# Scheduling mode of the whole program: which engines keep the order in which the code writes their instructions

A Trainium2 kernel in Tile, reviewed for correctness before it was run.

## The reference

~~~python
import math
import jax, jax.numpy as jnp
from jax import lax
import numpy as np
D_MODEL = 1024
BATCH = 1
SEQ = 256
DEPTH = 2
DEC_BATCH = 8
DEC_SEQ = 4
PAST_LEN = 2048
PAGE_SIZE = 128
N_MIXERS = 2
N_RET = (DEPTH + 1) // 2
N_GDN = DEPTH // 2
RET_HEADS = 4
RET_DK = D_MODEL // RET_HEADS
RET_DV = 2 * RET_DK
RET_QK_DIM = RET_HEADS * RET_DK
RET_V_DIM = RET_HEADS * RET_DV
RET_IN = 2 * RET_QK_DIM + 2 * RET_V_DIM
RET_CHUNK = 64
ROPE_BASE = 10000.0
GDN_K_HEADS = D_MODEL // 128
GDN_V_HEADS = 2 * GDN_K_HEADS
GDN_DK = 128
GDN_DV = 128
GDN_KEY_DIM = GDN_K_HEADS * GDN_DK
GDN_VAL_DIM = GDN_V_HEADS * GDN_DV
GDN_CONV_DIM = 2 * GDN_KEY_DIM + GDN_VAL_DIM
GDN_CONV_W = 4
GDN_IN = GDN_CONV_DIM + GDN_VAL_DIM + 2 * GDN_V_HEADS
GDN_CHUNK = 64
D_FF = 2816
FFN_CONV_W = 3
EPS = 1e-6
kernel_name = 'hybrid_retention_gdn_convffn_adaln_step'
def ada_rmsnorm(x, g, shift, scale):
    xf = x.astype(jnp.float32)
    xn = xf * lax.rsqrt(jnp.mean(xf * xf, axis=-1, keepdims=True) + EPS) * g.astype(jnp.float32)
    return (xn * (1.0 + scale[:, None, :]) + shift[:, None, :]).astype(x.dtype)
def causal_dwconv(x, buf, w):
    W = w.shape[0]
    T = x.shape[1]
    xp = jnp.concatenate([buf.astype(x.dtype), x], axis=1)
    out = sum(xp[:, i:i + T, :] * w[i].astype(x.dtype) for i in range(W))
    return out, xp[:, T:, :]
def rope(x, pos0):
    T, d = x.shape[2], x.shape[3]
    half = d // 2
    inv_freq = ROPE_BASE ** (-jnp.arange(half, dtype=jnp.float32) / half)
    pos = pos0 + jnp.arange(T, dtype=jnp.float32)
    ang = pos[:, None] * inv_freq[None, :]
    cos, sin = jnp.cos(ang), jnp.sin(ang)
    x1, x2 = x[..., :half], x[..., half:]
    return jnp.concatenate([x1 * cos - x2 * sin, x1 * sin + x2 * cos], axis=-1)
def l2norm(x):
    return x * lax.rsqrt(jnp.sum(x * x, axis=-1, keepdims=True) + EPS)
def to_chunks(a, N, C):
    B, H = a.shape[0], a.shape[1]
    return jnp.moveaxis(a.reshape((B, H, N, C) + a.shape[3:]), 2, 0)
def from_chunks(o):
    N, B, H, C, d = o.shape
    return jnp.moveaxis(o, 0, 2).reshape(B, H, N * C, d)
def retention_chunked(q, k, v, s0):
    B, H, T, dk = q.shape
    C = math.gcd(T, RET_CHUNK)
    N = T // C
    log_gamma = jnp.log(1.0 - 2.0 ** (-5.0 - jnp.arange(H, dtype=jnp.float32)))
    idx = jnp.arange(C, dtype=jnp.float32)
    diff = idx[:, None] - idx[None, :]
    causal = diff >= 0
    decay = jnp.where(causal[None], jnp.exp(jnp.where(causal, diff, 0.0)[None] * log_gamma[:, None, None]), 0.0)
    q_decay = jnp.exp((idx + 1.0)[None, :] * log_gamma[:, None])[None, :, :, None]
    k_decay = jnp.exp((C - 1.0 - idx)[None, :] * log_gamma[:, None])[None, :, :, None]
    chunk_decay = jnp.exp(C * log_gamma)[None, :, None, None]
    def step(S, inp):
        qc, kc, vc = inp
        intra = jnp.einsum('bhid,bhjd->bhij', qc, kc) * decay[None]
        o = jnp.einsum('bhij,bhjv->bhiv', intra, vc) + jnp.einsum('bhid,bhdv->bhiv', qc, S) * q_decay
        S = S * chunk_decay + jnp.einsum('bhjd,bhjv->bhdv', kc * k_decay, vc)
        return S, o
    S, o = lax.scan(step, s0, (to_chunks(q, N, C), to_chunks(k, N, C), to_chunks(v, N, C)))
    return from_chunks(o), S
def retention_mixer(h, pos0, s0, w_in, w_out):
    B, T, _ = h.shape
    proj = jnp.einsum('btd,de->bte', h, w_in).astype(jnp.float32)
    q = proj[..., :RET_QK_DIM]
    k = proj[..., RET_QK_DIM:2 * RET_QK_DIM]
    v = proj[..., 2 * RET_QK_DIM:2 * RET_QK_DIM + RET_V_DIM]
    g = proj[..., 2 * RET_QK_DIM + RET_V_DIM:]
    heads = lambda a, d: a.reshape(B, T, RET_HEADS, d).transpose(0, 2, 1, 3)
    q = rope(heads(q, RET_DK), pos0)
    k = rope(heads(k, RET_DK), pos0) * RET_DK ** -0.5
    v = heads(v, RET_DV)
    o, S = retention_chunked(q, k, v, s0.astype(jnp.float32))
    o = o * lax.rsqrt(jnp.mean(o * o, axis=-1, keepdims=True) + EPS)
    o = o.transpose(0, 2, 1, 3).reshape(B, T, RET_V_DIM) * jax.nn.silu(g)
    return jnp.einsum('bte,ed->btd', o.astype(h.dtype), w_out), S
def gated_delta_chunked(q, k, v, g, beta, s0):
    B, H, T, dk = q.shape
    dv = v.shape[-1]
    C = math.gcd(T, GDN_CHUNK)
    N = T // C
    idx = jnp.arange(C)
    tri_incl = idx[:, None] >= idx[None, :]
    tri_strict = idx[:, None] > idx[None, :]
    eye = jnp.eye(C, dtype=jnp.float32)
    def step(S, inp):
        qc, kc, vc, gc, bc = inp
        G = jnp.cumsum(gc, axis=-1)
        dG = G[..., :, None] - G[..., None, :]
        decay = jnp.exp(jnp.where(tri_incl, dG, -jnp.inf))
        kb = kc * bc[..., None]
        L = jnp.where(tri_strict, jnp.einsum('bhid,bhjd->bhij', kb, kc) * decay, 0.0)
        rhs = jnp.concatenate([vc * bc[..., None], kb * jnp.exp(G)[..., None]], axis=-1)
        sol = lax.linalg.triangular_solve(eye + L, rhs, left_side=True, lower=True, unit_diagonal=True)
        u, w = sol[..., :dv], sol[..., dv:]
        v_new = u - jnp.einsum('bhid,bhdv->bhiv', w, S)
        attn = jnp.einsum('bhid,bhjd->bhij', qc, kc) * decay
        o = jnp.einsum('bhid,bhdv->bhiv', qc * jnp.exp(G)[..., None], S) + jnp.einsum('bhij,bhjv->bhiv', attn, v_new)
        G_last = G[..., -1]
        S = S * jnp.exp(G_last)[..., None, None] + jnp.einsum('bhjd,bhjv->bhdv', kc * jnp.exp(G_last[..., None] - G)[..., None], v_new)
        return S, o
    S, o = lax.scan(step, s0, (to_chunks(q, N, C), to_chunks(k, N, C), to_chunks(v, N, C),
                               to_chunks(g, N, C), to_chunks(beta, N, C)))
    return from_chunks(o), S
def gdn_mixer(h, conv_buf, s0, w_in, w_conv, a_log, dt_bias, norm_w, w_out):
    B, T, _ = h.shape
    proj = jnp.einsum('btd,de->bte', h, w_in)
    mixed = proj[..., :GDN_CONV_DIM]
    z = proj[..., GDN_CONV_DIM:GDN_CONV_DIM + GDN_VAL_DIM]
    b = proj[..., GDN_CONV_DIM + GDN_VAL_DIM:GDN_CONV_DIM + GDN_VAL_DIM + GDN_V_HEADS]
    a = proj[..., GDN_CONV_DIM + GDN_VAL_DIM + GDN_V_HEADS:]
    conv, new_buf = causal_dwconv(mixed, conv_buf, w_conv)
    conv = jax.nn.silu(conv.astype(jnp.float32))
    q = conv[..., :GDN_KEY_DIM].reshape(B, T, GDN_K_HEADS, GDN_DK)
    k = conv[..., GDN_KEY_DIM:2 * GDN_KEY_DIM].reshape(B, T, GDN_K_HEADS, GDN_DK)
    v = conv[..., 2 * GDN_KEY_DIM:].reshape(B, T, GDN_V_HEADS, GDN_DV)
    rep = GDN_V_HEADS // GDN_K_HEADS
    q = jnp.repeat(l2norm(q), rep, axis=2) * GDN_DK ** -0.5
    k = jnp.repeat(l2norm(k), rep, axis=2)
    beta = jax.nn.sigmoid(b.astype(jnp.float32))
    g = -jnp.exp(a_log.astype(jnp.float32)) * jax.nn.softplus(a.astype(jnp.float32) + dt_bias.astype(jnp.float32))
    o, S = gated_delta_chunked(q.transpose(0, 2, 1, 3), k.transpose(0, 2, 1, 3), v.transpose(0, 2, 1, 3),
                               g.transpose(0, 2, 1), beta.transpose(0, 2, 1), s0.astype(jnp.float32))
    o = o.transpose(0, 2, 1, 3)
    zf = z.astype(jnp.float32).reshape(B, T, GDN_V_HEADS, GDN_DV)
    o = o * lax.rsqrt(jnp.mean(o * o, axis=-1, keepdims=True) + EPS) * norm_w.astype(jnp.float32) * jax.nn.silu(zf)
    out = jnp.einsum('bte,ed->btd', o.reshape(B, T, GDN_VAL_DIM).astype(h.dtype), w_out)
    return out, S, new_buf
def conv_ffn(h, buf, w_up, w_dw, b_dw, w_down):
    up = jnp.einsum('btd,df->btf', h, w_up)
    gate_br, val = up[..., :D_FF], up[..., D_FF:]
    conv, new_buf = causal_dwconv(gate_br, buf, w_dw)
    act = jax.nn.silu(conv + b_dw.astype(conv.dtype)) * val
    return jnp.einsum('btf,fd->btd', act, w_down), new_buf
def trunk(x, c, pos0, s_ret, s_gdn, s_gconv, s_fconv, p):
    cs = jax.nn.silu(c.astype(jnp.float32))
    new_ret, new_gdn, new_gconv, new_fconv = [], [], [], []
    for l in range(DEPTH):
        mod = cs @ p['w_ada'][l].astype(jnp.float32) + p['b_ada'][l].astype(jnp.float32)
        sh1, sc1, g1, sh2, sc2, g2 = jnp.split(mod, 6, axis=-1)
        h = ada_rmsnorm(x, p['norm_mix'][l], sh1, sc1)
        i = l // N_MIXERS
        if l % N_MIXERS == 0:
            out, S = retention_mixer(h, pos0, s_ret[i], p['w_ret_in'][i], p['w_ret_out'][i])
            new_ret.append(S.astype(s_ret.dtype))
        else:
            out, S, buf = gdn_mixer(h, s_gconv[i], s_gdn[i], p['w_gdn_in'][i], p['w_gdn_conv'][i],
                                    p['gdn_a_log'][i], p['gdn_dt_bias'][i], p['gdn_norm'][i], p['w_gdn_out'][i])
            new_gdn.append(S.astype(s_gdn.dtype))
            new_gconv.append(buf.astype(s_gconv.dtype))
        x = (x.astype(jnp.float32) + g1[:, None, :] * out.astype(jnp.float32)).astype(x.dtype)
        h = ada_rmsnorm(x, p['norm_ffn'][l], sh2, sc2)
        out, buf = conv_ffn(h, s_fconv[l], p['w_ffn_up'][l], p['w_ffn_dw'][l], p['b_ffn_dw'][l], p['w_ffn_down'][l])
        new_fconv.append(buf.astype(s_fconv.dtype))
        x = (x.astype(jnp.float32) + g2[:, None, :] * out.astype(jnp.float32)).astype(x.dtype)
    mod = cs @ p['w_ada_final'].astype(jnp.float32) + p['b_ada_final'].astype(jnp.float32)
    shf, scf = jnp.split(mod, 2, axis=-1)
    y = ada_rmsnorm(x, p['norm_final'], shf, scf)
    return y, jnp.stack(new_ret), jnp.stack(new_gdn), jnp.stack(new_gconv), jnp.stack(new_fconv)
def setup_inputs(seed: int = 0) -> dict:
    key = jax.random.key(seed)
    ks = jax.random.split(key, 32)
    f32 = jnp.float32
    nrm = lambda k, shape, s: s * jax.random.normal(k, shape, f32)
    inp = {}
    inp['x_prompt'] = nrm(ks[0], (BATCH, SEQ, D_MODEL), 1.0)
    inp['x_sample'] = nrm(ks[1], (DEC_BATCH, DEC_SEQ, D_MODEL), 1.0)
    inp['state_ret'] = nrm(ks[2], (N_RET, DEC_BATCH, RET_HEADS, RET_DK, RET_DV), 0.1)
    inp['state_gdn'] = nrm(ks[3], (N_GDN, DEC_BATCH, GDN_V_HEADS, GDN_DK, GDN_DV), 0.1)
    inp['state_gdn_conv'] = nrm(ks[4], (N_GDN, DEC_BATCH, GDN_CONV_W - 1, GDN_CONV_DIM), 1.0)
    inp['state_ffn_conv'] = nrm(ks[5], (DEPTH, DEC_BATCH, FFN_CONV_W - 1, D_FF), 1.0)
    inp['c_prompt'] = nrm(ks[6], (BATCH, D_MODEL), 1.0)
    inp['c_sample'] = nrm(ks[7], (DEC_BATCH, D_MODEL), 1.0)
    inp['w_ada'] = nrm(ks[8], (DEPTH, D_MODEL, 6 * D_MODEL), 0.5 * D_MODEL ** -0.5)
    inp['b_ada'] = nrm(ks[9], (DEPTH, 6 * D_MODEL), 0.02)
    inp['w_ada_final'] = nrm(ks[10], (D_MODEL, 2 * D_MODEL), 0.5 * D_MODEL ** -0.5)
    inp['b_ada_final'] = nrm(ks[11], (2 * D_MODEL,), 0.02)
    inp['norm_mix'] = 1.0 + nrm(ks[12], (DEPTH, D_MODEL), 0.02)
    inp['norm_ffn'] = 1.0 + nrm(ks[13], (DEPTH, D_MODEL), 0.02)
    inp['norm_final'] = 1.0 + nrm(ks[14], (D_MODEL,), 0.02)
    inp['w_ret_in'] = nrm(ks[15], (N_RET, D_MODEL, RET_IN), D_MODEL ** -0.5)
    inp['w_ret_out'] = nrm(ks[16], (N_RET, RET_V_DIM, D_MODEL), RET_V_DIM ** -0.5)
    inp['w_gdn_in'] = nrm(ks[17], (N_GDN, D_MODEL, GDN_IN), D_MODEL ** -0.5)
    inp['w_gdn_conv'] = nrm(ks[18], (N_GDN, GDN_CONV_W, GDN_CONV_DIM), GDN_CONV_W ** -0.5)
    inp['gdn_a_log'] = jnp.log(jax.random.uniform(ks[19], (N_GDN, GDN_V_HEADS), f32, 1.0, 16.0))
    dt = jnp.exp(jax.random.uniform(ks[20], (N_GDN, GDN_V_HEADS), f32, math.log(1e-3), math.log(1e-1)))
    inp['gdn_dt_bias'] = dt + jnp.log(-jnp.expm1(-dt))
    inp['gdn_norm'] = 1.0 + nrm(ks[21], (N_GDN, GDN_DV), 0.02)
    inp['w_gdn_out'] = nrm(ks[22], (N_GDN, GDN_VAL_DIM, D_MODEL), GDN_VAL_DIM ** -0.5)
    inp['w_ffn_up'] = nrm(ks[23], (DEPTH, D_MODEL, 2 * D_FF), D_MODEL ** -0.5)
    inp['w_ffn_dw'] = nrm(ks[24], (DEPTH, FFN_CONV_W, D_FF), FFN_CONV_W ** -0.5)
    inp['b_ffn_dw'] = nrm(ks[25], (DEPTH, D_FF), 0.02)
    inp['w_ffn_down'] = nrm(ks[26], (DEPTH, D_FF, D_MODEL), D_FF ** -0.5)
    return inp
def reference(x_prompt, x_sample, state_ret, state_gdn, state_gdn_conv, state_ffn_conv,
              c_prompt, c_sample, w_ada, b_ada, w_ada_final, b_ada_final,
              norm_mix, norm_ffn, norm_final, w_ret_in, w_ret_out,
              w_gdn_in, w_gdn_conv, gdn_a_log, gdn_dt_bias, gdn_norm, w_gdn_out,
              w_ffn_up, w_ffn_dw, b_ffn_dw, w_ffn_down):
    p = {'w_ada': w_ada, 'b_ada': b_ada, 'w_ada_final': w_ada_final, 'b_ada_final': b_ada_final,
         'norm_mix': norm_mix, 'norm_ffn': norm_ffn, 'norm_final': norm_final,
         'w_ret_in': w_ret_in, 'w_ret_out': w_ret_out,
         'w_gdn_in': w_gdn_in, 'w_gdn_conv': w_gdn_conv, 'gdn_a_log': gdn_a_log,
         'gdn_dt_bias': gdn_dt_bias, 'gdn_norm': gdn_norm, 'w_gdn_out': w_gdn_out,
         'w_ffn_up': w_ffn_up, 'w_ffn_dw': w_ffn_dw, 'b_ffn_dw': b_ffn_dw, 'w_ffn_down': w_ffn_down}
    z_ret = jnp.zeros((N_RET, BATCH, RET_HEADS, RET_DK, RET_DV), state_ret.dtype)
    z_gdn = jnp.zeros((N_GDN, BATCH, GDN_V_HEADS, GDN_DK, GDN_DV), state_gdn.dtype)
    z_gconv = jnp.zeros((N_GDN, BATCH, GDN_CONV_W - 1, GDN_CONV_DIM), state_gdn_conv.dtype)
    z_fconv = jnp.zeros((DEPTH, BATCH, FFN_CONV_W - 1, D_FF), state_ffn_conv.dtype)
    y_prompt, ret_p, gdn_p, gconv_p, fconv_p = trunk(x_prompt, c_prompt, 0, z_ret, z_gdn, z_gconv, z_fconv, p)
    y_sample, ret_s, gdn_s, gconv_s, fconv_s = trunk(x_sample, c_sample, PAST_LEN, state_ret, state_gdn,
                                                     state_gdn_conv, state_ffn_conv, p)
    return (y_prompt, y_sample, ret_p, gdn_p, gconv_p, fconv_p, ret_s, gdn_s, gconv_s, fconv_s)
_drawn_inputs = setup_inputs
def setup_inputs(seed=0):
    import zlib
    import numpy as np
    out = dict(_drawn_inputs(seed))
    spreads = {}
    factors = {'norm_ffn': 2.783,
     'norm_final': 8.523,
     'gdn_norm': 31.543,
     'b_ffn_dw': 8.0,
     'b_ada_final': 2.82}
    for name, (base, spread) in spreads.items():
        noise = np.random.default_rng([zlib.crc32(name.encode()), seed]).standard_normal(out[name].shape)
        drawn = base * np.exp(spread * noise) if base else spread * noise
        out[name] = __import__('jax').numpy.asarray(drawn.astype(out[name].dtype))
    for name, factor in factors.items():
        out[name] = (out[name] * factor).astype(out[name].dtype)
    return out
~~~

## The kernel before

This version deadlocked:

~~~text
DeadlockException: Deadlock detected!
Tile whi_899 (needed by I-901, InstTensorCopy from kernel.py::364) is waiting for a slot of tag 'whi' (without tag= or offset=, a tile's tag is its name) of pool 'weights' (bufs=3); all of that tag's slots are held by whi_674, whi_732, whi_814.
Tile more1_1019 (needed by I-1020, InstDMACopy from kernel.py::351) is waiting for a slot of tag 'more1' (without tag= or offset=, a tile's tag is its name) of pool 'ret_const' (bufs=3); all of that tag's slots are held by more1_638, more1_672, more1_730.
Tile pU0011_828 (needed by I-829, InstMatmult from kernel.py::793) is waiting for a slot of tag 's' of pool 'ps' (bufs=1); all of that tag's slots are held by pg02_818.
Tile km05_846 (needed by I-847, InstActivation from kernel.py::769) is waiting for a slot of tag 'km' of pool 'ret' (bufs=4); all of that tag's slots are held by km01_750, km02_752, km03_754, km04_844.
Tile raw_895 (needed by I-896, InstDMACopy from kernel.py::351) is waiting for a slot of tag 'raw' (without tag= or offset=, a tile's tag is its name) of pool 'weights' (bufs=4); all of that tag's slots are held by raw_808, raw_810, raw_812, raw_893.
Tile S101_1438 (needed by I-1439, InstDMACopy from kernel.py::761) is waiting for a slot of tag 'S' of pool 'ret' (bufs=4); all of that tag's slots are held by S001_746, S010_778, S011_780, S100_1436.
If the tiles on a line above must be live at the same time, raise bufs= for their tag or give some of them another tag.
[cut]
~~~

Parts that the change does not touch are left out, as marked.

~~~python
from contextlib import ExitStack
import numpy as np
import concourse.bass as bass
from concourse import mybir
F32 = mybir.dt.float32
F32R = mybir.dt.float32r
I32 = mybir.dt.int32
AF = mybir.ActivationFunctionType
ALU = mybir.AluOpType
AX = mybir.AxisListType
PSUM = bass.MemoryType.PSUM
P = 128
DM = 1024
KT = DM // P
TP, NB, TD = 256, 8, 4
TS = NB * TD
T = TP + TS
EPS = 1e-6
RH, RDK, RDV = 4, 256, 512
KH, VH = 8, 16
FF = 2816
FT = FF // P
HALF_TOK = (0, 128, T - 128)
RSQRT_MAGIC = 0x5F3759DF
QUANTUM = 6
INVERSE_STEPS = 12
DECAYS = 1
GDN_ORDER = [(s[0], int(s[1])) for s in "K0 V0 K1 A0 Z0 V1 K2 Z1 V2 K3 D0 V3 Z2 D1 D2 Z3 D3".split()]
N_ADA = sum(c == "A" for c, _ in GDN_ORDER)
PAIR_STEPS = (2,2,2,1)
STATE_STEPS = 1
CONV_STEPS = 3
RAW_RET = 3
S_BUFS = 4
ADA_EARLY = 4
RAW_FFN = 12
# ... lines 37 to 39 left out
FILL = ((5, F0), (8, F1), (F1 + N_ADA, F2))
FILLS0 = 5
FILLS1 = 6
FILLS = (FILLS0, FILLS1, 99)
AHEAD = 2
CST_AT = 4
TASKS = ("gdn_solves", "gdn_inverses", "gdn_scores_all", "gdn_samples_all", "gdn_decays_all")
DECAY_STEPS = 3
SCORE_STEPS = 2
GVT = 2
GROUP = 2
RAW = 4
BIG_C = 4
PA_TAGS = ("sa","sa")
LEVEL_STEPS = 3
LEVEL_TAG = "e"
GATE_STEPS = 3
SOLVE_STEPS = 1
SAMPLE_STEPS = 3
OUT_STEPS = 1
SQ_ADD = 5
QK_STEPS = 5
ROOT_STEPS = 4
V_STEPS = 2
ADA_TAG = "c"
UPD_BUFS = 3
UPD_STEPS = 6
GDN_TAGS = ["mm"]
RET_TAGS = ["mm", "c", "mm", "s"]
EARLY = 3
LATE = 1
FREE = 1
RAW_START = 8
LOOK = 2
T288 = 4
AHEAD_AT = 3
def shape_constants():
    c = {}
    f8, f4 = np.float64, np.float32
    c["ident"] = np.eye(P)
    half = RDK // 2
    inv = (10000.0 ** (-np.arange(half, dtype=f8) / half)).astype(f4)
    pos = np.concatenate([np.arange(TP), 2048 + np.arange(TS) // NB]).astype(f4)
    ang = (inv[:, None].astype(f4) * pos[None, :]).astype(f4).astype(f8)
    c["cos"], c["sin"] = np.cos(ang), np.sin(ang)
    gamma = 1.0 - 2.0 ** (-5.0 - np.arange(RH, dtype=f8))
    i = np.arange(TP)
    kscale = RDK**-0.5
    dec = np.zeros((P, RH, 3 * P))
    for h in range(RH):
        d = i[None, :] - np.arange(P)[:, None]
        m = np.where(d >= 0, gamma[h] ** np.maximum(d, 0), 0.0) * kscale
        dec[:, h, :TP], dec[:, h, TP:] = m, m[:, :P]
    c["rdec"] = dec.reshape(P, -1)
    kd = np.zeros((P, 2, RH))
    for jt in range(2):
        kd[:, jt, :] = gamma[None, :] ** (TP - 1 - (jt * P + np.arange(P)))[:, None] * kscale
    c["rkdec"] = kd.reshape(P, -1)
    tok = np.arange(P) % TS
    tt, bb = tok // NB, tok % NB
    c["rkdecs"] = gamma[None, :] ** (TD - 1 - tt)[:, None] * kscale
    ms = np.zeros((P, RH, TS))
    t32, b32 = np.arange(TS) // NB, np.arange(TS) % NB
    for h in range(RH):
        d = t32[None, :] - tt[:, None]
        ms[:TS, h, :] = (np.where((d >= 0) & (bb[:, None] == b32[None, :]), gamma[h] ** (-1.0 - tt[:, None]), 0.0) * kscale)[:TS]
    c["rmask"] = ms.reshape(P, -1)
    sel = np.zeros((P, RH, TS))
    for h in range(RH):
        sel[:, h, :] = (tok[:, None] == np.arange(TS)[None, :]) * gamma[h] ** (t32 + 1.0)[None, :]
    c["rsel"] = sel.reshape(P, -1)
    c["bmask"] = np.broadcast_to((np.arange(NB)[:, None] == b32[None, :]).reshape(1, -1), (P, NB * TS))
    c["pmask"] = (bb[:, None] == np.arange(NB)[None, :]).astype(f8)
    part = np.arange(P) // TS
    sign = np.zeros((P, 4))
    klo, vlo = part >= 2, part % 2 == 1
    sign[:, 0], sign[:, 1] = klo, 1 - 2 * klo
    sign[:, 2], sign[:, 3] = vlo, 1 - 2 * vlo
    c["sign"] = sign
    r = np.arange(P)
    c["after"] = r[:, None] > r[None, :]
    c["upto"] = r[:, None] <= r[None, :]
    c["not_upto"] = np.tile(np.where(c["upto"], 0.0, -65536.0), (1, 2))
    same = (r[:, None] // TS == r[None, :] // TS) & (bb[:, None] == bb[None, :])
    c["safter"] = same & (tt[:, None] > tt[None, :])
    c["supto"] = same & (tt[:, None] <= tt[None, :])
    c["sbefore"] = same & (tt[:, None] < tt[None, :])
    c["hvmask"] = part[:, None] == np.arange(4)[None, :]
    cols4 = np.zeros((P, 32, 8))
    for p in range(P):
        for j in range(8):
            cols4[p, 8 * (p // 32) + j, j] = 1.0
    c["unit"] = cols4.reshape(P, -1)
    sets = {
        "cst": ["ident"],
        "cst_b": ["bmask", "pmask", "sign"],
        "cst_a": ["cos", "sin"],
        "cst_r": ["rdec", "rkdec", "rkdecs", "rmask", "rsel"],
        "cst_g": ["upto", "safter", "supto", "sbefore", "hvmask"],
    }
    sets["unit"], sets["not_upto"] = ["unit"], ["not_upto", "after"]
    offs, arrays = {}, {}
    for name, keys in sets.items():
        o = 0
        for k in keys:
            offs[k] = (name, o, c[k].shape[1])
            o += c[k].shape[1]
        arrays[name] = np.ascontiguousarray(np.concatenate([c[k].astype(f8).astype(f4) for k in keys], 1))
    return offs, arrays
PRM = {"prm": ["bada", "norms"], "prm_b": ["gnorm", "wgc", "wfd0", "wfd1", "bfd0", "bfd1"]}
def fm(v):
    return np.ascontiguousarray(v).reshape(-1, P).T
def blocks_in(w, cols):
    k = w.shape[0] // P
    w = w.reshape(k, P, w.shape[1])
    return np.stack([w[:, :, c : c + P].transpose(1, 0, 2).reshape(P, k * P) for c in cols])
def blocks_out(w):
    out = []
    k0 = 0
    while k0 < w.shape[0]:
        n = min(4, (w.shape[0] - k0) // P)
        c = 1024 // n
        g = w[k0 : k0 + n * P].reshape(n, P, DM)
        for q in range(DM // c):
            out.append(g[:, :, q * c : (q + 1) * c].transpose(1, 0, 2).reshape(P, n * c))
        k0 += n * P
    return np.stack(out)
def lay_out(inp):
    d = {}
    xs = inp["x_sample"].transpose(1, 0, 2).reshape(TS, DM)
    x = np.concatenate([inp["x_prompt"][0], xs], 0)
    d["x"] = x.T.reshape(KT, P, T).transpose(1, 0, 2)
    cc = np.zeros((32, DM), np.float32)
    cc[0], cc[1:9] = inp["c_prompt"][0], inp["c_sample"]
    d["c"] = cc.T.reshape(KT, P, 32).transpose(1, 0, 2)
    wa = np.concatenate([inp["w_ada"][0], inp["w_ada"][1], inp["w_ada_final"]], 1)
    wa[:, : 2 * DM] = wa[:, : 2 * DM].reshape(DM, 2, 2, 512)[:, ::-1].transpose(0, 2, 1, 3).reshape(DM, 2 * DM)
    d["wada"] = wa.reshape(KT, P, 14, 1024).transpose(2, 0, 1, 3).reshape(14 * KT, P, 1024)
    parts = {
        "bada": fm(np.concatenate([inp["b_ada"].reshape(-1), inp["b_ada_final"]])),
        "norms": fm(np.concatenate([inp["norm_mix"][0], inp["norm_ffn"][0], inp["norm_mix"][1], inp["norm_ffn"][1], inp["norm_final"]])),
        "gnorm": fm(inp["gdn_norm"]),
        "wgc": fm(inp["w_gdn_conv"]),
        "wfd0": fm(inp["w_ffn_dw"][0]),
        "wfd1": fm(inp["w_ffn_dw"][1]),
        "bfd0": fm(inp["b_ffn_dw"][0]),
        "bfd1": fm(inp["b_ffn_dw"][1]),
    }
    offs = {}
    for name, keys in PRM.items():
        o = 0
        for k in keys:
            offs[k] = (name, o, parts[k].shape[1])
            o += parts[k].shape[1]
        d[name] = np.concatenate([parts[k] for k in keys], 1)
    cols = []
    for h in range(RH):
        cols += [h * 256, h * 256 + 128, 1024 + h * 256, 1024 + h * 256 + 128]
        cols += [2048 + h * 512 + m * 128 for m in range(4)]
        cols += [4096 + h * 512 + m * 128 for m in range(4)]
    d["wri"] = blocks_in(inp["w_ret_in"][0], cols)
    d["wro"] = blocks_out(inp["w_ret_out"][0])
    g = inp["w_gdn_in"][0]
    cols = []
    for q in range(4):
        cols += [1024 + q * 256, 1024 + q * 256 + 128, q * 256, q * 256 + 128]
        cols += [2048 + q * 512 + m * 128 for m in range(4)]
        cols += [4096 + q * 512 + m * 128 for m in range(4)]
    d["wgi"] = blocks_in(g, cols)
    d["wba"] = g[:, 6144:].reshape(KT, P, 32).transpose(1, 0, 2).reshape(1, P, KT * 32)
    d["wgo"] = blocks_out(inp["w_gdn_out"][0])
    for l in range(2):
        cols = []
        for m in range(FT):
            cols += [m * 128, FF + m * 128]
        d[f"wu{l}"] = blocks_in(inp["w_ffn_up"][l], cols)
        d[f"wd{l}"] = blocks_out(inp["w_ffn_down"][l])
        d[f"fcs{l}"] = inp["state_ffn_conv"][l].transpose(2, 1, 0).reshape(FT, P, 2 * NB).transpose(1, 0, 2)
    d["gcs"] = inp["state_gdn_conv"][0].transpose(2, 1, 0).reshape(32, P, 3 * NB).transpose(1, 0, 2)[:, GDN_TILES].reshape(P, 4, 8, 3 * NB)
    d["sr"] = inp["state_ret"][0]
    d["sg"] = inp["state_gdn"][0].reshape(NB, 4, 4, P, P).transpose(1, 3, 0, 2, 4)
    d["alog"] = np.broadcast_to(inp["gdn_a_log"], (P, VH))
    d["dtb"] = np.broadcast_to(inp["gdn_dt_bias"], (P, VH))
    d.update(shape_constants()[1])
    return {k: np.ascontiguousarray(v) for k, v in d.items()}, offs
GDN_TILES = np.concatenate([[8 + 2 * g, 9 + 2 * g, 2 * g, 2 * g + 1] + [16 + 4 * g + m for m in range(4)] for g in range(4)])
OUTS = {
    "y": (P, KT, T),
    "rp": (RH, RDK, RDV),
    "gp": (4, P, 4, P),
    "gcp": (P, 32, 3),
    "gcs_o": (P, 4, 8, 3 * NB),
    "fcp0": (P, FT, 2),
    "fcp1": (P, FT, 2),
    "fcs0_o": (P, FT, 2 * NB),
    "fcs1_o": (P, FT, 2 * NB),
    "rs": (NB, RH, RDK, RDV),
    "gs": (4, P, NB, 4, P),
}
def lay_back(o):
    y = o["y"].transpose(1, 0, 2).reshape(DM, T).T
    y_p = y[None, :TP]
    y_s = y[TP:].reshape(TD, NB, DM).transpose(1, 0, 2)
    ret_p = o["rp"][None, None]
    gdn_p = o["gp"].transpose(0, 2, 1, 3).reshape(1, 1, VH, P, P)
    gcp = np.empty_like(o["gcp"])
    gcp[:, GDN_TILES] = o["gcp"]
    gc_p = gcp.transpose(2, 1, 0).reshape(1, 1, 3, 4096)
    gcs = np.empty((P, 32, 3 * NB), np.float32)
    gcs[:, GDN_TILES] = o["gcs_o"].reshape(P, 32, 3 * NB)
    fc_p = np.stack([o[f"fcp{l}"].transpose(2, 1, 0).reshape(1, 2, FF) for l in range(2)])
    ret_s = o["rs"][None]
    gdn_s = o["gs"].transpose(2, 0, 3, 1, 4).reshape(1, NB, VH, P, P)
    gc_s = gcs.reshape(P, 32, 3, NB).transpose(3, 2, 1, 0).reshape(1, NB, 3, 4096)
    fc_s = np.stack([o[f"fcs{l}_o"].reshape(P, FT, 2, NB).transpose(3, 2, 1, 0).reshape(NB, 2, FF) for l in range(2)])
    return tuple(np.ascontiguousarray(v) for v in (y_p, y_s, ret_p, gdn_p, gc_p, fc_p, ret_s, gdn_s, gc_s, fc_s))
class Program:
    def __init__(self, ctx, tc, A, prm_offs, upto=99):
        self.ctx, self.tc, self.nc, self.A = ctx, tc, tc.nc, A
        self.upto = upto
        self.prm_offs = prm_offs
        self.cst_offs = shape_constants()[0]
        with tc.manual_schedule(engines={mybir.EngineType.PE}), ExitStack() as self.ctx:
            self.build()
    def pool(self, ctx, name, bufs=1, space=None):
        kw = {"space": space} if space else {}
        return ctx.enter_context(self.tc.tile_pool(name=name, bufs=bufs, **kw))
    def plan_weights(self):
        A = self.A
        ada = lambda ch: [("ada", ch, k, A["wada"][ch * KT + k]) for k in range(KT)]
        wl = lambda name, i0, n: [("w", name, 0, A[name][i]) for i in range(i0, i0 + n)]
        def mix(main, extra, first=2):
            step = (len(main) - first - 1) * GROUP / max(1, len(extra))
            out, e = [], 0
            for i, m in enumerate(main):
                out.append(m)
                while e * GROUP < len(extra) and i >= first + e * step:
                    out += extra[e * GROUP : (e + 1) * GROUP]
                    e += 1
            return out + extra[e * GROUP :]
        second, step = ada(1), -(-KT // (EARLY - LATE))
        plan = [ada(0)]
        for i in range(EARLY):
            plan[0] += wl("wri", i, 1) + second[i * step : (i + 1) * step]
        ret = []
        for h in range(RH):
            ret += wl("wri", 12 * h, 12)
            if h:
                ret += wl("wro", 4 * (h - 1), 4)
        ret += wl("wro", 12, 4)
        fill = [sum((ada(ch) for ch in range(*r)), []) for r in FILL]
        plan.append(mix(ret[EARLY:], ada(2) + ada(3) + ada(4)) + fill[0])
        for l in range(2):
            f = []
            for g in range(6):
                f += wl(f"wu{l}", 8 * g, 8 if g < 5 else 4)
                if g:
                    f += wl(f"wd{l}", 4 * (g - 1), 4)
            f += wl(f"wd{l}", 20, 2)
            early = sum((ada(ch) for ch in ((range(FILL[0][1], FILL[1][0]), range(FILL[2][1], 14))[l])), [])
            plan.append(mix(f, early) + (fill[1] if l == 0 else []))
            if l == 0:
                f = wl("wba", 0, 1)
                first = {"K": 0, "V": 4, "Z": 8}
                chunk, more = F1, []
                for c, g in GDN_ORDER:
                    if c == "A":
                        more = ada(chunk)
                        chunk += 1
                        continue
                    w = wl("wgo", 4 * g, 4) if c == "D" else wl("wgi", 12 * g + first[c], 4)
                    for i, b in enumerate(w):
                        f += more[2 * i : 2 * i + 2] + [b]
                    more = []
                plan.append(f + fill[2])
        self.plan = [(*b, ph) for ph, part in enumerate(plan) for b in part]
        order, n = [], 0
        for ph, part in enumerate(plan):
            idx = list(range(n, n + len(part)))
            n += len(part)
            head = idx[:AHEAD] if ph > 1 else []
            order = order[: len(order) - (len(fill[ph - 2]) - AHEAD_AT if head else 0)] + head + (order[len(order) - (len(fill[ph - 2]) - AHEAD_AT) :] if head else []) + idx[len(head) :]
        self.order = order
        self.to_prep = [i for i, b in enumerate(self.plan) if b[0] == "w"]
        self.n_dma = self.n_prep = self.n_use = 0
        self.raw, self.split = {}, {}
        self.extra, self.held = {}, {"raw": 0}
        self.ada_todo = [i for i, b in enumerate(self.plan) if b[0] == "ada"]
    def more_raw(self, pool, phase, n):
        self.extra[phase] = pool, n
        self.held[f"more{phase}"] = 0
    def load_raw(self, phase, n):
        pool, bufs = self.extra.get(phase, (None, 0))
        tag = f"more{phase}"
        if not bufs or self.held[tag] == bufs:
            pool, tag, bufs = self.wp, "raw", RAW
            if self.held[tag] == bufs:
                return None
        self.held[tag] += 1
        return tag, pool.tile([P, 1024], F32, tag=tag, name=tag, bufs=bufs)[:, :n]
    def pop_raw(self, n):
        tag, r = self.raw.pop(n)
        self.held[tag] -= 1
        return r
    def load(self):
        while self.n_dma < len(self.plan):
            n = self.order[self.n_dma]
            ap = self.plan[n][3]
            r = self.load_raw(self.plan[n][4], ap.shape[-1])
            if r is None:
                break
            self.nc.sync.dma_start(r[1], ap)
            self.raw[n] = r
            self.n_dma += 1
    def advance(self):
        nc = self.nc
        self.load()
        while self.to_prep and len(self.split) < LOOK and self.to_prep[0] in self.raw and (not self.hold or self.plan[self.to_prep[0]][4] == 0):
            n = self.to_prep.pop(0)
            r = self.pop_raw(n)
            c = r.shape[-1]
            pool, bufs = (self.extra[0][0], EARLY) if self.plan[n][4] == 0 else (self.wp, 3)
            hi = pool.tile([P, 1024], F32R, tag="whi", name="whi", bufs=bufs)
            lo = pool.tile([P, 1024], F32R, tag="wlo", name="wlo", bufs=bufs)
            nc.scalar.copy(hi[:, :c], r)
            nc.vector.tensor_tensor(lo[:, :c], r, hi[:, :c].bitcast(F32), ALU.subtract)
            self.split[n] = (hi[:, :c], lo[:, :c])
    def ada_due(self, most=999):
        while most and self.n_use < len(self.plan) and self.plan[self.n_use][0] == "ada":
            n = self.n_use
            self.n_use += 1
            if n == self.ada_todo[0]:
                most -= 1
                self.advance()
                self.ada_next()
    def ada_next(self):
        n = self.ada_todo.pop(0)
        _, ch, k = self.plan[n][:3]
        self.ada_step(ch, k, self.pop_raw(n))
    def ada_early(self, most):
        while most and self.ada_todo and self.ada_todo[0] in self.raw:
            most -= 1
            self.ada_next()
    def weights(self, name):
        self.ada_due()
        assert self.plan[self.n_use][1] == name, (self.plan[self.n_use][:3], name)
        self.advance()
        w = self.split.pop(self.n_use)
        self.n_use += 1
        self.advance()
        return w
    def ada_step(self, ch, k, r):
        nc = self.nc
        if k == 0:
            self.adaP = self.aux("adaP", self.ada_tag)
        rv = r.rearrange("p (c g f) -> p c g f", c=2, g=4)
        for g in range(4):
            nc.tensor.matmul(
                self.adaP[32 * g : 32 * g + 32, 0:256], lhsT=self.cs[:, k, :], rhs=rv[:, :, g, :],
                start=(k == 0), stop=(k == KT - 1), skip_group_check=True,
            )
        if k == KT - 1:
            ev = self.tmp.tile([P, T], F32, tag="t288", name="adaev", bufs=T288)[:, 0:256]
            nc.scalar.copy(ev, self.adaP[:, 0:256])
            pt = self.aux("adaT")
            for c in range(2):
                nc.tensor.transpose(pt[:, c * P : (c + 1) * P], ev[:, c * P : (c + 1) * P], self.ident)
            pt = pt[:, 0:256].rearrange("p (m r) -> p m r", r=32)[:, :, 0:9]
            for m, m0, n in ((0, 8 + 4 * ch, 4), (4, 4 * ch, 4)) if ch < 2 else ((0, 8 * ch, 8),):
                bias = self.prm("bada")[:, m0 : m0 + n].unsqueeze(2).to_broadcast([P, n, 9])
                nc.vector.tensor_tensor(self.mod[:, m0 : m0 + n, :], pt[:, m : m + n], bias, ALU.add)
    def spawn(self, gen):
        self.side.append(gen)
        return gen
    def step(self, gen):
        self.busy = True
        try:
            next(gen)
        except StopIteration:
            self.side.remove(gen)
        self.busy = False
    def tick(self):
        if not self.busy:
            self.clock += 1
            for gen in list(self.side):
                self.step(gen)
    def wait(self, d, key):
        while key not in d:
            self.tick()
    def pause(self, n):
        for _ in range(n):
            yield
    def lag(self, d, key, n):
        while key not in d or self.clock < d[key] + n:
            yield
    BANKS = {"mm": 2, "a": 1, "b": 2, "c": 1, "e": 1, "s": 1}
    def aux(self, name, tag="b"):
        return self.ps.tile([P, 512], F32, tag=tag, name=name, bufs=self.BANKS[tag])
    def mmt(self, name):
        self.n_mm += 1
        return self.aux(name, self.mm_tags[self.n_mm % len(self.mm_tags)])
    def prm(self, k):
        name, o, n = self.prm_offs[k]
        return self.cst_t[name][:, o : o + n]
    def cst(self, k):
        name, o, n = self.cst_offs[k]
        return self.cst_t[name][:, o : o + n]
    def load_cst(self, pool, name, eng, after=None):
        t = self.cst_t[name] = pool.tile([P, self.A[name].shape[1]], F32, tag=name, name=name)
        if after is not None:
            self.nc.gpsimd.tensor_copy(t[:, 0:1], after)
        eng.dma_start(t, self.A[name])
    def product(self, out, w, kts, c0, m, xs, k0=0, k1=None):
        hi, lo = w
        xh, xl = xs
        k1 = k1 or kts
        seq = [(a, b, k) for a, b in ((hi, xh), (hi, xl), (lo, xh)) for k in range(k0, k1)]
        for i, (a, b, k) in enumerate(seq):
            av = a.rearrange("p (k c) -> p k c", k=kts)
            self.nc.tensor.matmul(
                out, lhsT=av[:, k, c0 : c0 + m], rhs=b[:, k, :], start=(k0 == 0 and i == 0), stop=(k1 == kts and i == len(seq) - 1)
            )
            if (i + 1) % QUANTUM == 0:
                self.tick()
    def rsqrt(self, out, src, scale, eps, name):
        nc = self.nc
        sh = list(src.shape)
        tl = lambda t, dt=F32: self.tmp.tile(sh, dt, tag=f"rs{t}{sh[-1]}", name=f"rs{t}_{name}", bufs=2)
# ... lines 468 to 474 left out
    def token_rsqrt(self, ssum, scale, name):
# ... lines 476 to 480 left out
        r = self.tmp.tile([P, 3], F32, tag="tr", name=f"tr_{name}", bufs=2)
# ... lines 482 to 489 left out
    def now(self, gen):
        while True:
            try:
                next(gen)
            except StopIteration as e:
                return e.value
    def split_x(self, hi, lo, src, pool_lo=True):
# ... lines 497 to 503 left out
    def squares(self, m, end=False):
        nc = self.nc
        if m == 0:
            s = self.tmp.tile([P, T], F32, tag="ssum", name="ssum", bufs=1)
            self.ssum = [s]
        else:
            s = self.tmp.tile([P, T], F32, tag="t288", name="sq", bufs=T288)
# ... lines 511 to 515 left out
    def modulated(self, norm, sh, sc, name, hi, lo=None, rb=None, m0=0, m1=KT):
        nc = self.nc
        n, ms = m1 - m0, slice(m0, m1)
        am = self.tmp.tile([P, KT, 9], F32, tag="am", name=f"am_{name}", bufs=2)[:, 0:n]
# ... lines 520 to 526 left out
        hs = self.tmp.tile([P, T], F32, tag="t288", name=f"hs_{name}", bufs=T288)[:, : n * TS].rearrange("p (m t) -> p m t", m=n)
# ... lines 528 to 540 left out
        for i in range(n):
            m = m0 + i
            h = self.tmp.tile([P, T], F32, tag="t288", name=f"h_{name}", bufs=T288)[:, :TP]
# ... lines 544 to 548 left out
    def h_tiles(self, name):
        return tuple(self.hp.tile([P, KT, T], F32R, tag=t, name=f"{t}_{name}") for t in ("hh", "hl"))
# ... lines 551 to 592 left out
    def down(self, wn, acts, kts, gate, last):
        nc = self.nc
        per = 2 if kts == 4 else 4
        for q in range(8 // per):
            w = self.weights(wn)
            for j in range(per):
# ... lines 599 to 604 left out
                t = self.tmp.tile([P, TD, NB], F32, tag="dt", name="dt", bufs=2)
# ... lines 606 to 618 left out
    def retention(self, hs, after):
        nc, A = self.nc, self.A
        with ExitStack() as ctx:
            rp = self.rp = self.pool(ctx, "ret")
            ap = self.pool(ctx, "ract", bufs=1)
            pend = None
            for h in range(RH):
                last = h == RH - 1
                qk = rp.tile([P, 2, 2, T], F32, tag="qk", name=f"qk{h}", bufs=1)
                for s in range(2):
                    p1 = self.proj(hs, f"p1{h}{s}", "wri")
                    p2 = self.proj(hs, f"p2{h}{s}", "wri")
                    t = [rp.tile([P, T], F32, tag=f"rt{i}", name=f"rt{i}", bufs=1) for i in range(4)]
# ... lines 632 to 639 left out
                vT = rp.tile([P, 4, T], F32, tag="vT", name=f"vT{h}", bufs=1)
                vq = rp.tile([P, 4, 4, TS], F32, tag="vq", name=f"vq{h}", bufs=1)
# ... lines 642 to 646 left out
                sg = rp.tile([P, 4, T], F32, tag="sg", name=f"sg{h}", bufs=1)
# ... lines 648 to 654 left out
                ah = ap.tile([P, 4, T], F32R, tag="ah", name=f"ah{h}")
                al = ap.tile([P, 4, T], F32R, tag="al", name=f"al{h}")
# ... lines 657 to 664 left out
    def ret_attention(self, h, d):
        nc, A, rp = self.nc, self.A, self.rp
        q, k = d["qk"][:, 0], d["qk"][:, 1]
        mk = lambda sh, dt: rp.tile(sh, dt, tag=f"st{dt}{sh[-1]}", name="st", bufs=1)
# ... lines 669 to 673 left out
        at = rp.tile([P, 3 * P], F32, tag="at", name=f"at{h}", bufs=1)
        nc.vector.tensor_tensor(at, pA[:, 0:384], self.cst("rdec")[:, h * 384 : (h + 1) * 384], ALU.mult)
        kq = rp.tile([P, 2, 4, TS], F32, tag="kq", name=f"kq{h}", bufs=1)
        qm = rp.tile([P, 2, NB, TS], F32, tag="qm", name=f"qm{h}", bufs=1)
# ... lines 678 to 687 left out
        kt = rp.tile([P, 2, RDK], F32, tag="kt", name=f"kt{h}", bufs=1)
# ... lines 689 to 697 left out
        ats = rp.tile([P, TS], F32, tag="ats", name=f"ats{h}", bufs=1)
        nc.vector.tensor_tensor(ats, pR[:, RDK : RDK + TS], self.cst("rmask")[:, h * TS : (h + 1) * TS], ALU.mult)
        kr = rp.tile([P, RDK], F32, tag="kr", name=f"kr{h}", bufs=1)
        nc.scalar.activation(kr, pR[:, 0:RDK], AF.Copy, scale=self.cst("rkdecs")[:, h : h + 1])
        kst = rp.tile([P, RDK], F32R, tag="kst", name=f"kst{h}", bufs=1)
# ... lines 703 to 707 left out
        vt = rp.tile([P, 2, RDV], F32, tag="vt", name=f"vt{h}", bufs=1)
# ... lines 709 to 718 left out
        vr = rp.tile([P, RDV], F32, tag="vr", name=f"vr{h}", bufs=1)
        nc.scalar.copy(vr, pW)
        vst = rp.tile([P, RDV], F32R, tag="vst", name=f"vst{h}", bufs=1)
# ... lines 722 to 727 left out
        oT = rp.tile([P, 4, T], F32, tag="oT", name=f"oT{h}", bufs=1)
        ss = rp.tile([P, T], F32, tag="oss", name=f"oss{h}", bufs=1)
        for m in range(4):
# ... lines 731 to 736 left out
            sq = rp.tile([P, T], F32, tag="osq", name=f"osq{h}", bufs=2) if m else ss
# ... lines 738 to 745 left out
        for c in range(2):
# ... lines 747 to 750 left out
            so = rp.tile([P, RDV], F32, tag="so", name=f"so{h}{c}", bufs=1)
            nc.scalar.copy(so, pS)
            nc.gpsimd.dma_start(A["rp"][h, c * P : (c + 1) * P, :], so)
    def ret_states(self, h, d, qm, kst, vst, ats, vr):
        nc, A, rp = self.nc, self.A, self.rp
        gamma4 = float((1.0 - 2.0 ** (-5.0 - h)) ** TD)
        S = {}
        def load(bb):
            for c in range(2):
                S[bb, c] = rp.tile([P, 4, RDV], F32, tag="S", name=f"S{h}{bb}{c}", bufs=S_BUFS)
# ... lines 761 to 763 left out
        for bb in range(2):
            kms = []
            for g in range(4):
                b = 4 * bb + g
                km = rp.tile([P, RDK], F32R, tag="km", name=f"km{h}{b}", bufs=4)
# ... lines 769 to 778 left out
            if bb:
# ... lines 780 to 782 left out
                o4 = rp.tile([P, RDV], F32, tag="o4", name=f"o4{h}", bufs=1)
# ... lines 784 to 795 left out
    def ffn(self, l, hs, gate, after):
        nc, A = self.nc, self.A
        with ExitStack() as ctx:
            fp = self.pool(ctx, f"ffn{l}")
            ap = self.pool(ctx, f"fact{l}", bufs=2)
            self.mm_tags = ["mm", "c", "mm", "s"]
            self.more_raw(fp, 2 + 2 * l, RAW_FFN)
            if l:
                self.spawn(self.gdn_states(fp))
            halo = fp.tile([P, FT, 2 * NB + TS], F32, tag="halo", name="fhalo")
            nc.sync.dma_start(halo[:, :, 0 : 2 * NB], A[f"fcs{l}"])
            tail = fp.tile([P, FT, 2], F32, tag="tail", name="ftail")
            wd, bd = self.prm(f"wfd{l}"), self.prm(f"bfd{l}")
            pend = None
            for g in range(6):
                n = 4 if g < 5 else 2
                ah = ap.tile([P, 4, T], F32R, tag="ah", name=f"fah{l}{g}")
                al = ap.tile([P, 4, T], F32R, tag="al", name=f"fal{l}{g}")
                for j in range(n):
# ... lines 815 to 818 left out
                    cv = fp.tile([P, T], F32, tag="cv", name="cv", bufs=3)
# ... lines 820 to 840 left out
    def gdn(self, hs, after):
        nc = self.nc
        with ExitStack() as ctx:
            gp = self.gp = self.pool(ctx, "gdn")
            self.gap = self.pool(ctx, "gact")
            self.dp = self.pool(ctx, "gdram", space=bass.MemoryType.DRAM)
            self.load_cst(gp, "cst_g", nc.scalar)
            t = lambda tag, shape, dt=F32: gp.tile(shape, dt, tag=tag, name=tag, bufs=1)
# ... lines 849 to 851 left out
            nu = gp.tile([P, 512], F32, tag="bigs", name="nu", bufs=3)[:, 0:384]
# ... lines 853 to 891 left out
    def gdn_gates(self, hs):
        nc, gp, A = self.nc, self.gp, self.A
        t = lambda tag, shape, dt=F32: gp.tile(shape, dt, tag=tag, name=tag, bufs=1)
# ... lines 895 to 962 left out
    def gdn_conv(self, g, i, p, halo, out=None):
# ... lines 964 to 967 left out
        cv = self.gp.tile([P, T], F32, tag="cv", name="gcv", bufs=2)
# ... lines 969 to 978 left out
    def big(self, shape, dt, task, size, n, nr):
        m = int(np.prod(shape[1:]))
        if dt == F32:
            v = self.gp.tile([P, size], dt, tag=f"big{task}", name=f"big{task}", bufs=n)[:, 0:m]
        else:
            v = self.gp.tile([P, 512], dt, tag=f"bigr{task}", name=f"bigr{task}", bufs=nr)[:, 0:m]
# ... lines 985 to 989 left out
    def gdn_kq(self, g, hs, d):
        nc, gp, A = self.nc, self.gp, self.A
        t = lambda tag, shape, dt=F32, bufs=1: gp.tile(shape, dt, tag=tag, name=f"{tag}_{g}", bufs=bufs)
# ... lines 993 to 1012 left out
    def gdn_norms(self, g, d):
        nc, gp = self.nc, self.gp
        t = lambda tag, shape, dt=F32, bufs=1: gp.tile(shape, dt, tag=tag, name=f"{tag}_{g}", bufs=bufs)
# ... lines 1016 to 1081 left out
    def gdn_decays(self, g, d):
        nc, gp = self.nc, self.gp
        t = lambda tag, shape, dt=F32, bufs=1: gp.tile(shape, dt, tag=tag, name=f"{tag}_{g}", bufs=bufs)
# ... lines 1085 to 1095 left out
        rss = gp.tile([P, P], F32, tag="t05", name=f"t05_{g}", bufs=8)
# ... lines 1097 to 1117 left out
    def gdn_scores(self, g, d):
        nc, gp = self.nc, self.gp
        kqT, sc, D = d["kqT"], d["sc"], d["decays"]
        nn = gp.tile([P, 4, 384], F32, tag="gnn", name=f"gnn_{g}", bufs=2)
# ... lines 1122 to 1139 left out
    def gdn_inverse(self, g, d):
        nc, gp = self.nc, self.gp
        t = lambda tag, shape, dt=F32, bufs=1: gp.tile(shape, dt, tag=tag, name=f"{tag}_{g}", bufs=bufs)
# ... lines 1143 to 1151 left out
        ld = self.dp.tile([8, 4, 32, 32], F32, tag="ld", name=f"ld{g}", bufs=1)
        nc.sync.dma_start(ld.rearrange("h b j i -> (b j) h i"), nd.rearrange("p v h i -> p (v h) i"))
        X = t("X", [P, 32, 32])
# ... lines 1155 to 1179 left out
        ud = self.dp.tile([8, 4, 32, 32], F32, tag="ud", name=f"ud{g}", bufs=1)
# ... lines 1181 to 1185 left out
        TT, TA = self.TT, self.TA
# ... lines 1187 to 1226 left out
    def gdn_values(self, g, hs, a):
        nc, gp = self.nc, self.gp
        t = lambda tag, shape, dt=F32, bufs=1: gp.tile(shape, dt, tag=tag, name=f"{tag}_{g}", bufs=bufs)
# ... lines 1230 to 1238 left out
    def gdn_turn(self, g, a):
        nc, gp = self.nc, self.gp
        t = lambda tag, shape, dt=F32, bufs=1: gp.tile(shape, dt, tag=tag, name=f"{tag}_{g}", bufs=bufs)
# ... lines 1242 to 1261 left out
    def gdn_gate(self, g, hs, d):
        sz = self.gap.tile([P, 4, T], F32, tag="al", name=f"sz{g}", bufs=2)
# ... lines 1264 to 1267 left out
    def gdn_samples(self, g, a):
        nc, gp, A = self.nc, self.gp, self.A
        t = lambda tag, shape, dt=F32, bufs=1: gp.tile(shape, dt, tag=tag, name=f"{tag}_{g}", bufs=bufs)
        big = lambda sh, dt=F32: self.big(sh, dt, "s", 512, 3, 1)
        small = lambda: gp.tile([P, P], F32, tag="t05", name=f"t05_{g}", bufs=8)
        kqd, rr, vs = a["kqd"], a["rr"], a["vs"]
        S = []
# ... lines 1275 to 1332 left out
    def gdn_states(self, fp):
        nc, A = self.nc, self.A
        t = lambda tag, shape, dt=F32, bufs=1: fp.tile(shape, dt, tag="u" + tag, name="u" + tag, bufs=bufs)
        mk = lambda sh, dt: t(f"st{dt}{sh[-1]}", sh, dt)
        S = {}
# ... lines 1338 to 1381 left out
    def gdn_heads(self, g, a):
        nc, gp, A = self.nc, self.gp, self.A
        t = lambda tag, shape, dt=F32, bufs=1: gp.tile(shape, dt, tag=tag, name=f"{tag}_{g}", bufs=bufs)
# ... lines 1385 to 1425 left out
    def gdn_finish(self, g, a):
        nc, gp, A = self.nc, self.gp, self.A
        t = lambda tag, shape, dt=F32, bufs=1: gp.tile(shape, dt, tag=tag, name=f"{tag}_{g}", bufs=bufs)
# ... lines 1429 to 1481 left out
        ah = self.gap.tile([P, 4, T], F32R, tag="ah", name=f"gah{g}")
        al = self.gap.tile([P, 4, T], F32R, tag="al", name=f"gal{g}", bufs=2)
# ... lines 1484 to 1486 left out
    def build(self):
        nc, tc, ctx, A = self.nc, self.tc, self.ctx, self.A
        self.plan_weights()
        self.side, self.busy, self.clock = [], False, 0
        self.ada_tag, self.hold = "a", False
        self.mm_tags, self.n_mm = RET_TAGS, 0
        cp = self.cp = self.pool(ctx, "const")
        self.wp = self.pool(ctx, "weights")
        self.hp = self.pool(ctx, "hp")
        self.tmp = self.pool(ctx, "tmp")
        self.ps = self.pool(ctx, "ps", space=PSUM)
        ct = cp.tile([P, KT, 32], F32, tag="c", name="c")
        nc.sync.dma_start(ct, A["c"])
        self.cst_t = {}
        self.x = cp.tile([P, KT, T], F32, tag="x", name="x")
# ... lines 1502 to 1505 left out
        self.ones = cp.tile([P, P], F32, tag="ones", name="ones")
# ... lines 1507 to 1509 left out
        self.mod = cp.tile([P, 112, 9], F32, tag="mod", name="mod")
        self.ue = cp.tile([P, 4, P], F32, tag="ue", name="ue")
        self.kd = cp.tile([P, 4, 2, TS], F32, tag="kd", name="kd")
        self.egl = cp.tile([P, VH, NB], F32, tag="egl", name="egl")
        for m in range(KT):
            self.squares(m)
        with ExitStack() as ret:
            rc = self.pool(ret, "ret_const")
            self.more_raw(rc, 1, RAW_RET)
            with ExitStack() as start:
                self.more_raw(self.pool(start, "start"), 0, RAW_START)
                hs = self.first_h(rc)
# ... lines 1522 to 1525 left out
    def finish(self):
        nc = self.nc
        yt = self.hp.tile([P, KT, T], F32, tag="hh", name="yt")
# ... lines 1529 to 1531 left out
def make(inputs, upto=99):
    import concourse.bacc as bacc
    import concourse.tile as tile
    arrays, prm_offs = lay_out({k: np.asarray(v) for k, v in inputs.items()})
    nc = bacc.Bacc("TRN2", target_bir_lowering=False, num_devices=1)
    A = {}
    for n, a in arrays.items():
        A[n] = nc.dram_tensor("in_" + n, a.shape, mybir.dt.from_np(a.dtype), kind="ExternalInput").ap()
    for n, s in OUTS.items():
        A[n] = nc.dram_tensor("out_" + n, s, F32, kind="ExternalOutput").ap()
    with tile.TileContext(nc) as tc, ExitStack() as ctx:
        Program(ctx, tc, A, prm_offs, upto)
    return nc, {"in_" + n: a for n, a in arrays.items()}
def kernel(**inputs):
# ... lines 1546 to 1550 left out
~~~

## The change

The kernel interleaves its own work by hand: `product` calls `tick()` every `QUANTUM` matmuls, and side generators emit attention, state and solve work between the projections. Previously only the tensor engine kept that written order, and the scheduler placed the other engines' instructions by priority. This version calls `tc.manual_schedule()` with no engine list, so that every engine and DMA queue follows the written order. Loads, weight splits and evacuations then no longer run ahead of earlier-written work on their own engine or queue and hold slots.

~~~diff
--- before.py
+++ after.py
@@ -258,9 +258,9 @@
         self.ctx, self.tc, self.nc, self.A = ctx, tc, tc.nc, A
         self.upto = upto
         self.prm_offs = prm_offs
         self.cst_offs = shape_constants()[0]
-        with tc.manual_schedule(engines={mybir.EngineType.PE}), ExitStack() as self.ctx:
+        with tc.manual_schedule(), ExitStack() as self.ctx:
             self.build()
     def pool(self, ctx, name, bufs=1, space=None):
         kw = {"space": space} if space else {}
         return ctx.enter_context(self.tc.tile_pool(name=name, bufs=bufs, **kw))
~~~

## The check

The check is the build for the chip, then a run in the instruction-level simulator with its race detector on. The run must end, and the outputs must be finite and agree with the reference within bounds. The ways it can end:

A. it passes
B. a data race: two accesses to the same memory (SBUF, PSUM or DRAM) that nothing orders, a PSUM bank conflict among them
C. a semaphore race: a wait that different increments can meet, or an increment or clear that is not ordered with a wait and can change what the wait sees
D. deadlock or hang: instructions wait on each other for ever, whether the build finds the cycle, the simulator stops, or the run times out
E. NaN or inf turns up in an output or on the way
F. wrong values: finite, but they differ from the reference by more than the check allows
G. a read of memory that was never written or still holds another tile's data, or an access out of bounds
H. the build refuses the kernel: no space, an operand or instruction that the hardware rules do not allow, or a check of the builder such as low-precision accumulation
I. the chip stops the program with an error

## The review, before the run

The change touches one line and alters no value, shape, dtype or address. The question is whether the written order can run with the slots each tag has, and whether the old deadlock came from the engines that were reordered or from the tensor engine, which was already in order.

**PSUM tag `s` (least trust).** `BANKS` gives `s` one buffer. In the retention phase two users share it:
- `RET_TAGS = ["mm", "c", "mm", "s"]` sends every fourth projection output of the retention phase there through `mmt`.
- The matmul at line 793, inside `ret_states`, writes `pU…` there.

The old message says `pU0011_828`, needed by I-829, waits for `pg02_818`. Tiles and instructions share one counter, as `whi_899` with I-901 and `km05_846` with I-847 show.

A projection is `product` over three hi/lo pairs and `KT` = 8 tiles, so 24 matmuls. `if (i + 1) % QUANTUM == 0: self.tick()` fires after 6, 12, 18 and 24. From tile 818, six matmuls take about 819 to 824. The tick then steps the side generator, and its matmul into `pU0011` is I-829. At most ten instructions fit between, so the 24 matmuls of `pg02` cannot all precede I-829.

On the tensor engine the order is therefore: some matmuls of `pg02`, then I-829, then the rest of `pg02`. I-829 needs the only `s` slot. That slot is released only after the last matmul of `pg02` and its evacuation, and those matmuls stand behind I-829 on the same engine. The cycle lies in PE order plus slot release, and no other engine is needed to close it. `engines={mybir.EngineType.PE}` already imposed that order; the new call keeps it and adds the rest.

**Whether the other waits were the cause.** The remaining lines read as consequences.
- `whi`: three slots, `LOOK` = 2 ahead plus one in use. The holders `whi_674`, `whi_732`, `whi_814` fit the current weight and two ahead, so the current product is unfinished.
- `km`: four slots, held by `km01` to `km04`, whose matmuls stand behind the stuck PE.
- `S`: `S101_1438` belongs to the next head and waits on earlier states.
- `raw` and `more1`: the prefetch queue has filled up behind stalled consumers. Ordering the other engines shortens this list of run-ahead work but does not move I-829 past `pg02`.

**Raising buffers elsewhere.** Nothing here changes `BANKS`, whose sum is 2+1+2+1+1+1 = 8. A [128, 512] fp32 tile fills a bank, and the Trainium skill's PSUM page gives eight banks of 2 KiB per partition. There is no spare bank that could have given `s` a second slot.

**Checked and found safe, or unaffected.**
- `load_raw` and `pop_raw` count held raw tiles in written order, and the reads follow the pop at once in `advance` and `ada_next`.
- `split` holds at most `LOOK` entries beside the weight in use, within three slots.
- Semaphores and data dependencies come from Tile, and none are written by hand in the visible code.
- Accumulation flags: `product` starts on its first matmul when `k0` is 0 and stops on its last when `k1` equals `kts`. `ada_step` uses four separate 32-partition quadrants.
- The hi/lo split arithmetic, masks and layouts are the same as before. Numerics matter only if the build completes.

Part of the code is left out, including the call at line 793, but the tool message states the tag, the buffer count and the holder. The only way out would be a default for `manual_schedule()` that frees PE order, and the bare call reads as all engines.

Chances: A 4%, B 1%, C 0.5%, D 91%, E 0.5%, F 1%, G 0.5%, H 1%, I 0.5%.

Forecast: D.

## The result

The version deadlocked.

~~~text
DeadlockException: Deadlock detected!
Tile pU0011_828 (needed by I-829, InstMatmult from kernel.py::793) is waiting for a slot of tag 's' of pool 'ps' (bufs=1); all of that tag's slots are held by pg02_818.
Tile km05_846 (needed by I-847, InstActivation from kernel.py::769) is waiting for a slot of tag 'km' of pool 'ret' (bufs=4); all of that tag's slots are held by km01_750, km02_752, km03_754, km04_844.
Tile raw_895 (needed by I-896, InstDMACopy from kernel.py::351) is waiting for a slot of tag 'raw' (without tag= or offset=, a tile's tag is its name) of pool 'weights' (bufs=4); all of that tag's slots are held by raw_808, raw_810, raw_812, raw_893.
If the tiles on a line above must be live at the same time, raise bufs= for their tag or give some of them another tag.
  line 1547, in kernel: nc, arrays = make(inputs)
  line 1542, in make: with tile.TileContext(nc) as tc, ExitStack() as ctx:
~~~

## The repair

A later version passed the same check. Against the failing version:

~~~diff
--- before.py
+++ after.py
@@ -253,19 +253,19 @@
     gc_s = gcs.reshape(P, 32, 3, NB).transpose(3, 2, 1, 0).reshape(1, NB, 3, 4096)
     fc_s = np.stack([o[f"fcs{l}_o"].reshape(P, FT, 2, NB).transpose(3, 2, 1, 0).reshape(NB, 2, FF) for l in range(2)])
     return tuple(np.ascontiguousarray(v) for v in (y_p, y_s, ret_p, gdn_p, gc_p, fc_p, ret_s, gdn_s, gc_s, fc_s))
 class Program:
     def __init__(self, ctx, tc, A, prm_offs, upto=99):
         self.ctx, self.tc, self.nc, self.A = ctx, tc, tc.nc, A
         self.upto = upto
         self.prm_offs = prm_offs
         self.cst_offs = shape_constants()[0]
-        with tc.manual_schedule(), ExitStack() as self.ctx:
+        with tc.block(schedule_with_timeline_sim=True), ExitStack() as self.ctx:
             self.build()
     def pool(self, ctx, name, bufs=1, space=None):
         kw = {"space": space} if space else {}
         return ctx.enter_context(self.tc.tile_pool(name=name, bufs=bufs, **kw))
     def plan_weights(self):
         A = self.A
         ada = lambda ch: [("ada", ch, k, A["wada"][ch * KT + k]) for k in range(KT)]
         wl = lambda name, i0, n: [("w", name, 0, A[name][i]) for i in range(i0, i0 + n)]
         def mix(main, extra, first=2):
~~~

## Why

**The fault.** The PE's written order asks for the single `s` bank a second time before the first user of that bank is finished. The changed line, `with tc.manual_schedule(), ExitStack() as self.ctx:`, keeps that order. The line before it, with `engines={mybir.EngineType.PE}`, had fixed it already. Both runs print the same line: `pU0011_828`, needed by I-829, waits for tag `s`, and `pg02_818` holds it.

**Code order.** Tiles and instructions are numbered from one counter, as `km05_846` with I-847 shows. The holder, `pg02_818`, comes first and the waiter, `pU0011_828`, second. Only the nine numbers 819 to 827 lie between them.

`product` issues three hi/lo pairs over `KT` = 8 tiles, which makes 24 matmuls into one output. It calls `self.tick()` after every `QUANTUM` = 6. So at most nine of the matmuls for `pg02` can precede I-829. The tick after the sixth fits: it steps a side generator, and the matmul at line 793 in `ret_states` is emitted in the middle of the projection.

**Who waits for whom.** `pg02` has its slot because it was written first. It gives the slot back only after its last matmul and its evacuation. At least 15 of its matmuls stand behind I-829 on the PE, and I-829 cannot start without the slot. `BANKS` gives `s` one buffer, so the cycle closes on the PE alone.

**The other lines of the message.** I-847 is an activation and waits for a `km` slot. I-896 is the load at line 351, `self.nc.sync.dma_start(r[1], ap)`, and waits for a `raw` slot. These read as the first stuck instructions of two more in-order streams behind the stalled PE.

The earlier list also had `whi_899` (I-901) and `more1_1019` (I-1020). By `nc.scalar.copy(hi[:, :c], r)` and line 351, these would now stand behind I-847 and I-896 on the same engine or queue, and both are gone. The `S101_1438` line is gone too; the queue of its load is in a left-out line. Ordering the other engines removed work that had run ahead and left the cycle in place.

**The repair.** It is the one line `with tc.block(schedule_with_timeline_sim=True), ExitStack() as self.ctx:`, and nothing else changes. The PE is no longer held to the written order. The remaining matmuls of `pg02`, whose slot is already held, can be placed before I-829. `pg02` is then evacuated and the bank passes on.

Slot counts and tags are the same and the full check passed. The hang is therefore removed, not hidden. The conflict in the written order stays in the code, and both runs with PE order kept ended on it.

The tool's advice to raise `bufs=` has no room here. `BANKS` sums to eight, and the Trainium skill's page "PSUM — Partial Sum Buffer" gives eight banks per partition, so another tag would have to give one up. Keeping written order and taking `"s"` out of `RET_TAGS` would separate this pair (not run).

**Not settled.** The bodies of `proj` and of the loop around line 793 are left out. No run shows whether further cycles lie behind this one under written order. How `tc.block` orders each engine is inferred from the passing check. Which consumers keep the `raw` slots full is not shown.

## On a chip

The build refuses the kernel, so no program reaches a chip. If this order with these slot waits were emitted, the PE would wait for a bank that cannot be freed before its own later matmuls run, and the kernel would hang. That rests on the code and on the Trainium skill's page "Debugging Trainium Hangs", which names an unsatisfiable set of dependencies as a cause; it was not run.

## The review in hindsight

The review was right in letter and cause. Two steps decided it. One counted the numbers between tile 818 and I-829 against the 24 matmuls of a projection. The other saw that the old `engines={mybir.EngineType.PE}` "already imposed that order", so that the change could not move I-829 past `pg02`.

Its statement that ordering the other engines "shortens this list of run-ahead work" also came true: the `whi`, `more1` and `S` lines are gone and the `s` line is unchanged.

One small looseness does not affect the result. "At most ten instructions fit between" counts tile 828 itself, so the bound is nine.

## What to carry to other kernels

When a deadlock message names a waiter and a holder, place both in code order and see which engine's order joins them before changing the scheduling mode. If that engine was already in order and its order closes the cycle, ordering more engines does not break the cycle. Where side work is woven into the middle of an accumulation, give it a PSUM tag that the open accumulation does not use, or let the scheduler finish the open group first. Sum the banks of all tags before following advice to raise `bufs=`.
